# A change to a kernel

A Trainium2 kernel in raw Bass. Each change is traced through the code before it is run; then its result is given, and at the end why.

## The inputs

From the reference program:

~~~python
D_MODEL = 1024
BATCH = 1
SEQ = 256
DEPTH = 2
DEC_BATCH = 8
DEC_SEQ = 4
PAST_LEN = 2048
PAGE_SIZE = 128
N_MIXERS = 2
N_CONV_LAYERS = (DEPTH + N_MIXERS - 1) // N_MIXERS
N_RET_LAYERS = DEPTH // N_MIXERS
CONV_DIM = D_MODEL
CONV_WIDTH = 3
RET_HEADS = 4
RET_DK = D_MODEL // RET_HEADS
RET_DV = 2 * RET_DK
RET_CHUNK = 128
ROPE_BASE = 10000.0
N_MEM = 256
XA_HEADS = 4
XA_DIM = D_MODEL // XA_HEADS
XA_WIDTH = XA_HEADS * XA_DIM
N_GROUPS = 4
EXPERTS_PER_GROUP = 8
N_EXPERTS = N_GROUPS * EXPERTS_PER_GROUP
TOP_K_IN_GROUP = 2
EXPERT_FF = 256
EPS = 1e-6
CONV_MIX_W = 3 * CONV_DIM
CONV_IN = CONV_MIX_W + XA_WIDTH
CONV_OUT_IN = CONV_DIM + XA_WIDTH
RET_MIX_W = 2 * RET_HEADS * RET_DK + 2 * RET_HEADS * RET_DV
RET_IN = RET_MIX_W + XA_WIDTH
RET_OUT_IN = RET_HEADS * RET_DV + XA_WIDTH
kernel_name = 'hybrid_conv_retention_hmoe_step'
_drawn_inputs = setup_inputs
def setup_inputs(seed: int = 0) -> dict:
    key = jax.random.key(seed)
    ks = jax.random.split(key, 24)
    f32 = jnp.float32
    def nrm(k, shape, scale):
        return jax.random.normal(k, shape, f32) * scale
    return {
        'x_prompt': nrm(ks[0], (BATCH, SEQ, D_MODEL), 1.0),
        'x_sample': nrm(ks[1], (DEC_BATCH, DEC_SEQ, D_MODEL), 1.0),
        'state_conv': nrm(ks[2], (N_CONV_LAYERS, DEC_BATCH, CONV_WIDTH - 1, CONV_DIM), 1.0),
        'state_ret': nrm(ks[3], (N_RET_LAYERS, DEC_BATCH, RET_HEADS, RET_DK, RET_DV), 0.25),
        'cache_mem_k': nrm(ks[4], (DEPTH, DEC_BATCH, N_MEM, XA_HEADS, XA_DIM), 1.0),
        'cache_mem_v': nrm(ks[5], (DEPTH, DEC_BATCH, N_MEM, XA_HEADS, XA_DIM), 1.0),
        'mem_prompt': nrm(ks[6], (BATCH, N_MEM, D_MODEL), 1.0),
        'norm_mix': 1.0 + nrm(ks[7], (DEPTH, D_MODEL), 0.02),
        'norm_ffn': 1.0 + nrm(ks[8], (DEPTH, D_MODEL), 0.02),
        'mem_norm': 1.0 + nrm(ks[9], (DEPTH, D_MODEL), 0.02),
        'w_mem_kv': nrm(ks[10], (DEPTH, D_MODEL, 2 * XA_WIDTH), D_MODEL ** -0.5),
        'conv_w_in': nrm(ks[11], (N_CONV_LAYERS, D_MODEL, CONV_IN), D_MODEL ** -0.5),
        'conv_w': nrm(ks[12], (N_CONV_LAYERS, CONV_WIDTH, CONV_DIM), CONV_WIDTH ** -0.5),
        'conv_w_out': nrm(ks[13], (N_CONV_LAYERS, CONV_OUT_IN, D_MODEL), CONV_OUT_IN ** -0.5),
        'ret_w_in': nrm(ks[14], (N_RET_LAYERS, D_MODEL, RET_IN), D_MODEL ** -0.5),
        'ret_gn': 1.0 + nrm(ks[15], (N_RET_LAYERS, RET_HEADS * RET_DV), 0.02),
        'ret_w_out': nrm(ks[16], (N_RET_LAYERS, RET_OUT_IN, D_MODEL), RET_OUT_IN ** -0.5),
        'moe_w_group': nrm(ks[17], (DEPTH, D_MODEL, N_GROUPS), D_MODEL ** -0.5),
        'moe_w_router': nrm(ks[18], (DEPTH, D_MODEL, N_EXPERTS), D_MODEL ** -0.5),
        'moe_w_gate_up': nrm(ks[19], (DEPTH, N_EXPERTS, D_MODEL, 2 * EXPERT_FF), D_MODEL ** -0.5),
        'moe_w_down': nrm(ks[20], (DEPTH, N_EXPERTS, EXPERT_FF, D_MODEL), EXPERT_FF ** -0.5),
        'final_norm': 1.0 + nrm(ks[21], (D_MODEL,), 0.02),
    }
def setup_inputs(seed=0):
    import zlib
    import numpy as np
    out = dict(_drawn_inputs(seed))
    spreads = {}
    factors = {'mem_norm': 2.768, 'ret_gn': 3.099, 'final_norm': 2.752}
    for name, (base, spread) in spreads.items():
        noise = np.random.default_rng([zlib.crc32(name.encode()), seed]).standard_normal(out[name].shape)
        drawn = base * np.exp(spread * noise) if base else spread * noise
        out[name] = __import__('jax').numpy.asarray(drawn.astype(out[name].dtype))
    for name, factor in factors.items():
        out[name] = (out[name] * factor).astype(out[name].dtype)
    return out
~~~

## The kernel

This version passes the check below. Parts that the changes do not touch are left out, as marked.

~~~python
from contextlib import ExitStack
import numpy as np
import concourse.bass as bass
from concourse import mybir
F32 = mybir.dt.float32
I32 = mybir.dt.int32
U32 = mybir.dt.uint32
ALU = mybir.AluOpType
ACT = mybir.ActivationFunctionType
AX = mybir.AxisListType
P = 128
D = 1024
# ... lines 13 to 15 left out
T = TP + TD
PAST = 2048
NM = 256
H = 4
# ... lines 20 to 24 left out
SLOT = 4096
R = 7
# ... lines 27 to 44 left out
def pack_sequence(l):
    out = []
    for i in range(PACKS):
        out += [("gu", (l, i, c)) for c in range(4)]
        if l == 0 and i == 0:
            out.append(("kv1", 0))
        if l == 0 and i in MEMORY_IN:
            out.append(("kv1", MEMORY_IN[i]))
# ... lines 53 to 59 stand in the diff
         + [("kc1", c) for c in range(4)] + [("vc1", c) for c in range(4)] + [("rout", c) for c in range(6)])
SEQ = SEQ_A + pack_sequence(0) + SEQ_B + pack_sequence(1)
EXTRA = {("gu", (0, 1, 1)): 0, ("gu", (0, 1, 2)): 4, ("gu", (1, 1, 1)): 1, ("gu", (1, 1, 2)): 2, ("gu", (1, 1, 3)): 3,
# ... lines 63 to 69 left out
                   ("gu", (1, 3, 1)): (("dn", (1, 2, 1)), ("gu", (1, 3, 0)))}
HELD_BEFORE = {("dn", (1, 2, 1)): ("gu", (1, 1, 1)), ("gu", (1, 3, 0)): ("gu", (1, 1, 2)),
               ("dn", (0, 2, 1)): ("gu", (0, 1, 1)), ("dn", (0, 2, 0)): ("gu", (0, 1, 2))}
# ... lines 73 to 79 stand in the diff
def constant_columns():
    cols = [("ident", P), ("ones", P), ("tri", P), ("cos", T), ("sin", T),
            ("decay", H * 2 * P), ("dmask", TD), ("inner", H * NS), ("tail", 2 * H), ("kvm", 2 * H), ("fold", P),
# ... lines 83 to 98 left out
def build(nc, a):
    with ExitStack() as ctx:
# ... lines 101 to 103 left out
        def S(name):
            if name not in sems:
                sems[name] = ctx.enter_context(nc.semaphore(name))
            return sems[name]
# ... lines 108 to 111 left out
        hT_ = sb("hT", KD * T)
        small = sb("small", 64)
        arena = sb("arena", 20992)
        bank = [ctx.enter_context(nc.psum_tensor(f"bank{i}", [P, 512], F32)) for i in range(8)]
        def C(name, rows=P):
            o, w = CC[name]
            return cst[0:rows, o:o + w]
# ... lines 119 to 121 left out
        def ar(off, n):
            return arena[:, off:off + n]
        def v3(ap, k):
            return ap.rearrange("p (k t) -> p k t", k=k)
        def v4(ap, o, k):
            return ap.rearrange("p (o k n) -> p o k n", o=o, k=k)
        HM1, KTO, VO, SQO, CATO, PHO, QMO = 0, 2048, 4096, 6144, 8448, 15360, 18688
        xT, hT = v3(xT_[:, :], KD), v3(hT_[:, :], KD)
# ... lines 130 to 132 left out
        sq = v3(ar(SQO, KD * T), KD)
        cat = v3(ar(CATO, 24 * T), 24)
# ... lines 135 to 137 left out
        qx = v3(ar(PHO, 8 * T), 8)
# ... lines 139 to 146 left out
        kept = v3(ar(PHO + 2752, T), 2)
        u_sb = v3(ar(PHO + 2752 + T, T), 2)
        held = AT[("held", 0)] % R * SLOT
# ... lines 150 to 156 stand in the diff
        stc = v3(ar(PHO + 2304, 128), 8)
        cvp = v3(ar(PHO + 2432, 16), 8)
        cvs = v3(ar(PHO + 2448, 128), 8)
# ... lines 160 to 163 left out
        qTh, kTh = v3(ar(PHO, 576), 2), v3(ar(PHO + 576, 576), 2)
        vtok = v3(ar(PHO + 2304, 1024), 2)
        s1, on = v3(ar(HM1, 1024), 2), v3(ar(HM1 + 1024, 1024), 2)
        ktail, ST = v3(ar(SQO, 512), 2), ar(SQO + 512, 384)
        rot = ar(SQO + 896, 288)
        dec = CATO + 16 * T
        early = v3(ar(CATO + 2048, KD * T), KD)
        cosr, sinr = ar(SQO + 1184, T), ar(SQO + 1472, T)
# ... lines 172 to 174 left out
        th = [ar(SQO + 1184 + 288 * i, T) for i in range(2)]
        bn6, mv, gv = small[:, 36:48], small[:, 48:52], small[:, 52:56]
        idle = small[0:1, 62:63]
        nrm = ar(PHO + 2752, 576)
        ms, rstd = nrm[:, 0:288], nrm[:, 288:576]
        ro = [PHO]
# ... lines 181 to 219 left out
        def landed(eng, name):
            n = AT[name]
            eng.wait_ge(S(f"landed{n % R}"), 16 * LOADS[name])
            return slot(n % R)
        def beside(name):
            half, waves = SLOT // 2, CC["cos"][0]
            return {0: (ar(CATO + 2048, half), ar(CATO + 4096, half)),
# ... lines 227 to 230 left out
                    5: (ar(CATO, 1024), ar(SQO + 768, 1536), ar(QMO + 1472, 512), ar(KTO + 1024, 1024)),
                    6: (ar(CATO, 1024), ar(SQO + 768, 1536), router[:, 0:512], cst[:, waves:waves + 1024]),
                    8: (ar(KTO, SLOT),), 9: (ar(CATO + 2048, SLOT),), 10: (ar(CATO + 2048, SLOT),),
                    11: (hT_[:, 0:half], ar(VO, half))}[EXTRA[name]]
        def first_half():
            waves = CC["cos"][0]
            return ar(PHO + ROUTE + 2304, 1536), cst[:, waves + 1088:waves + 1600]
# ... lines 238 to 245 left out
        def chain(eng, key, ins):
            counts[key] = counts.get(key, 0) + 1
# ... lines 248 to 255 stand in the diff
        DECODE = JOBS.index(None)
        GATE_ORDER = (2, 3, 0, 1)
# ... lines 258 to 263 left out
        def wait_used(eng, name):
# ... lines 265 to 269 left out
            sem, v = {"kv0": ("kv_sum", 2 * (c + 1)), "kv1": ("kv_sum", 8 + 2 * (c + 1)),
                      "cin": ("cin_sum", 7 * c + 6), "rin": ("rin_sum", rin_count(c + 1, 0) if k == "rin" else 0),
                      "held": ("rin_sum", rin_count(RIN_BLOCKS[-1], 7)),
# ... lines 273 to 280 left out
        MIXING = {"c11": 1, "s4": 2, "u3": 3, "c22": 4, "s1": 5, "c21": 6, "s3": 7, "s2": 8, "c12": 9}
        def mixed_by(what, c):
# ... lines 283 to 311 left out
        def out_summed(i, what, c):
            return (0, 3 * 3 + 5 * len(RIN_BLOCKS))[i] + 3 * c + {"s3": 1, "s1": 2, "s4": 3}[what]
        def out_kept(i, c):
            return (CIN_KEPT, CIN_KEPT + 3 + 3 * len(RIN_BLOCKS))[i] + c + 1
        def out_quarter(i, c, q):
            return v4(slot(AT[(("cout", "rout")[i], c)] % R)[:, q * quarter:(q + 1) * quarter], 2, 4)
        def out_turned(i, b):
            at = ((CATO + 16 * T, KTO), (SQO, PHO + ROUTE, CATO))[i][b]
# ... lines 320 to 325 left out
        out_u = (v3(ar(PHO + 2752 + T, T), 2), v3(ar(HM1 + 1024, T), 2))
        def rin_count(c, p):
            return sum(7 if d in RIN_BLOCKS else 4 for d in range(c)) + p
        def rin_mixed(what, c):
            return RIN_FIRST + 4 + 5 * RIN_BLOCKS.index(c) + ("c11", "u3", "c22", "c21", "c12").index(what) + 1
        def rin_kept(what, c):
            return CIN_KEPT + 3 + 3 * RIN_BLOCKS.index(c) + ("p1", "u2", "p5").index(what) + 1
        def rin_summed(what, c):
            return 3 * 3 + 5 * RIN_BLOCKS.index(c) + {"s3": 1, "s2": 3, "s1": 4, "s4": 5}[what]
        def rin_quarter(c, q):
            w = slot(AT[("rin", c)] % R)[:, q * quarter:(q + 1) * quarter]
            return [v3(w[:, 512 * o:512 * o + 512], 4) for o in range(2)]
        def rin_whole(c, q):
# ... lines 339 to 345 stand in the diff
        def cin_banks(c):
            return [v3(bank[4 * (c % 2) + n][:, 0:T], 2) for n in range(4)]
        @block.sync
        def _(sp):
# ... lines 350 to 421 left out
            for name in RING:
# ... lines 423 to 429 left out
                if n >= R:
                    wait_used(sp, RING[n - R])
                if name == ("rin", 1):
                    sp.wait_ge(S("rin_sum"), 1)
# ... lines 434 to 436 left out
                elif name == SPLIT:
                    sp.dma_start(slot(n % R)[:, half:SLOT], src[:, half:SLOT]).then_inc(S(f"landed{n % R}"), 16)
                elif name == RING[-1]:
                    sp.dma_start(slot(n % R)[:, 0:half], src[:, 0:half]).then_inc(S("last_half"), 16)
                    sp.dma_start(slot(n % R)[:, half:SLOT], src[:, half:SLOT]).then_inc(S(f"landed{n % R}"), 16)
                else:
                    sp.dma_start(slot(n % R)[:, 0:src.shape[1]], src).then_inc(S(f"landed{n % R}"), 16)
# ... lines 444 to 448 left out
            for k0, k1 in ((0, 4), (6, 8)):
                sp.wait_ge(S("normed"), NORM_DONE["final"] - KD + k1)
                sp.dma_start(a["out_y"][:, k0:k1], hT[:, k0:k1]).then_inc(S("outputs_stored"), 16)
        @block.tensor
        def _(pe):
# ... lines 454 to 492 left out
            def attention(i):
# ... lines 494 to 506 left out
                def scores(p):
                    h, tb = divmod(p, 2)
                    if p >= 2:
                        pe.wait_ge(S("exp_done"), 9 * i + JOBS.index(p - 2) + 1)
# ... lines 511 to 584 left out
            def project_out(i):
                name, last = ("cout", "rout")[i], OUT_CHUNKS[i] - 1
                top, side, third, fifth = out_banks()
# ... lines 588 to 664 left out
                pe.wait_ge(S("mixing"), tile_done(i, 4 + TOKEN_TILE))
# ... lines 666 to 772 left out
            def experts(L):
# ... lines 774 to 802 left out
                def last_quarters():
                    i = PACKS - 1
                    pe.wait_ge(S("last_half"), 16)
                    down_quarter(0, slot(AT[RING[-1]] % R)).then_inc(S("y_sum"), 1)
                    down_quarter(1, landed(pe, RING[-1])).then_inc(S("y_sum"), 1)
# ... lines 808 to 904 left out
            def project_in(name, c, src, drained):
                outs = rin_banks(c) if name == "rin" else [bank[4 * (c % 2) + o][:, 0:T] for o in range(4)]
                w = landed(pe, (name, c)).rearrange("p (o k n) -> p o k n", o=4, k=KD)
                for o in range(4):
                    drained(c, o)
                    for k in range(KD):
                        if src is early and o == 0:
                            pe.wait_ge(S("early"), k + 1)
                        mm = pe.matmul(outs[o], w[:, o, k, :], src[:, k, :],
                                       start=(k == 0), stop=(k == KD - 1))
                    mm.then_inc(S(name + "_sum"), 1)
                    if src is early and o == 1:
                        norm_sum("mix1", T)
# ... lines 918 to 938 left out
            def conv_in(c):
                top, side, third, fifth = cin_banks(c)
# ... lines 941 to 943 left out
                if c >= 2:
                    pe.wait_ge(S("mixing"), mixed_by("c12", c - 2))
# ... lines 946 to 963 left out
            pe.wait_ge(S("mixing"), mixed_by("c12", 6))
# ... lines 965 to 972 left out
            def state_quad(h, n):
                half, dt = divmod(n, 2)
                pe.wait_ge(S("kvar_ready"), 2 * h + half + 1)
                pe.wait_ge(S("r_vdec"), h + 1)
                if n == 0 and h < H - 1:
                    pe.wait_ge(S("mixing"), rin_mixed("c12", 3 * h + 3))
                elif n == 0:
                    pe.wait_ge(S("d_odec"), H)
                    pe.wait_ge(S("r_head"), H)
                    pe.wait_ge(S("d_ocr"), H)
                for j in range(4):
                    if n:
                        pe.wait_ge(S("d_state"), 16 * h + 4 * (n - 1) + j + 1)
                    g = slice(32 * j, 32 * j + 32)
                    pe.matmul(quad_banks(h)[j][:, :], kvar[half][g, dt * P:(dt + 1) * P], vdec[g, :],
                              start=True, stop=True).then_inc(S("d_add"), 1)
            def block_product(out, w, x, first):
# ... lines 990 to 993 left out
                mm.then_inc(S("rin_sum"), 1)
            def block_in(c, begins, between, later=lambda n: None):
                top, side, third, fifth = block_banks(c)
                landed(pe, ("rin", c))
                begins("top")
                block_product(top, rin_quarter(c, 0), hT[:, 0:4, 0:half_t], True)
                begins("side")
                block_product(side, rin_quarter(c, 1), hT[:, 4:8, 0:half_t], True)
                begins("third")
                pe.wait_ge(S("mixing"), RIN_FIRST + 4)
                pe.wait_ge(S("sums"), rin_summed("s3", c))
                block_product(third, rin_quarter(c, 2), turned_[2], True)
                pe.wait_ge(S("sums"), rin_summed("s2", c))
                pe.wait_ge(S("kept"), rin_kept("p1", c))
                block_product(top, second_w, turned_[1], False)
                between()
                begins("fifth")
                pe.wait_ge(S("sums"), rin_summed("s1", c))
                block_product(fifth, first_w, turned_[0], True)
                later(0)
                pe.wait_ge(S("mixing"), rin_mixed("c11", c))
                block_product(side, rin_quarter(c, 3), turned_[3], True)
                later(1)
                pe.wait_ge(S("sums"), rin_summed("s4", c))
                pe.wait_ge(S("kept"), rin_kept("u2", c))
                block_product(top, rin_quarter(c, 1), hT[:, 4:8, half_t:T], False)
            def query_begins(h):
                def begins(what):
                    if what == "top":
                        pe.wait_ge(S("mixing"), rin_mixed("c12", 3 * h + 2))
                    elif what == "side":
                        pe.wait_ge(S("mixing"), rin_mixed("c21", 3 * h + 2))
                    else:
                        pe.wait_ge(S("r_s1out"), 2 * h + (1 if what == "third" else 2))
                return begins
            def gate_begins(h):
                def begins(what):
                    if what == "top" and h:
                        pe.wait_ge(S("d_state"), 16 * (h - 1) + 13)
                    elif what == "side" and h:
                        pe.wait_ge(S("d_state"), 16 * (h - 1) + 14)
# ... lines 1035 to 1040 left out
            def fold_outputs(h):
                pe.wait_ge(S("mixing"), rin_mixed("c22", 3 * h + 2))
                pe.wait_ge(S("kept"), rin_kept("p5", 3 * h + 2))
# ... lines 1044 to 1047 left out
            def values(h):
# ... lines 1049 to 1051 left out
                for b in range(2):
                    if h and b:
                        pe.wait_ge(S("r_head"), h)
                    for k in range(KD):
                        mm = pe.matmul(bank[4 + b][:, :], hT[:, k, b * P:(b + 1) * P], w[:, k, :],
                                       start=(k == 0), stop=(k == KD - 1))
                        if k == KD - 1:
                            mm.then_inc(S("rin_sum"), 1)
# ... lines 1060 to 1065 left out
                mm.then_inc(S("rin_sum"), 2)
# ... lines 1067 to 1097 left out
            def retention(h):
                pe.wait_ge(S("r_ktail"), 2 * h + 2)
                if h:
                    pe.wait_ge(S("d_state"), 16 * h)
# ... lines 1102 to 1114 left out
            def cross_states(h):
                pe.wait_ge(S("mixing"), rin_mixed("u3", 3 * h + 2))
# ... lines 1117 to 1128 left out
            def turn_outputs(h):
                for c in range(2):
                    pe.wait_ge(S("r_normed"), 2 * h + c + 1)
                    for e in range(4):
                        mm = pe.transpose(bank[5 + c][:, e * P:(e + 1) * P], on[:, c, e * P:(e + 1) * P], C("ident"))
                    mm.then_inc(S("r_oturn"), 1)
            QUAD_AFTER = {(0, 7): 0, (1, 3): 1, (1, 7): 2}
            project_in("rin", 0, early, lambda c, o: None)
            pe.wait_ge(S("normed"), NORM_DONE["mix1"])
            for h in range(H):
                values(h)
                keys_and_scores(h)
                block_in(3 * h + 2, gate_begins(h), lambda: retention(h))
                cross_states(h)
                turn_outputs(h)
                if h < H - 1:
# ... lines 1145 to 1162 stand in the diff
            project_out(1)
            route(1)
            experts(1)
        @block.scalar
        def _(act):
            def squares(name, src, n, ready):
# ... lines 1169 to 1177 left out
                act.activation(ms[:, 0:n], bank[7][:, 0:n], ACT.Sqrt, scale=1.0 / D, bias=G("eps")) \
                   .then_inc(S("ms_out"), 1)
            def rows_out(i, k):
# ... lines 1181 to 1183 left out
                if k >= KD - 2:
                    act.activation(htok3[:, P * (k % 2):P * (k % 2) + P], bank[5 + 2 * (k % 2)][:, 2 * P:3 * P], ACT.Copy)
                act.activation(htok_[:, 0:2, k * P:(k + 1) * P], v3(bank[5 + 2 * (k % 2)][:, 0:2 * P], 2), ACT.Copy) \
                   .then_inc(S("htok_out"), 1)
            def keep_out(i):
                top, side, third, fifth = out_banks()
                for c in range(OUT_CHUNKS[i] - 1):
# ... lines 1191 to 1193 left out
                    act.activation(out_u[i], top, ACT.Copy).then_inc(S("kept"), 1)
            def residual_squares(i):
                keep_out(i)
                for k in range(KD):
                    if k:
                        rows_out(i, k - 1)
                    if k == KD - 1:
                        act.wait_ge(S("partial"), (KD - 1) * (i + 1))
                        act.activation(lpart[0:NG + NE, :], bank[6][0:NG + NE, 0:T], ACT.Copy) \
                           .then_inc(S("partial_out"), 1)
                    act.wait_ge(S("mixing"), tile_done(i, k))
                    act.activation(sq[:, k, :], xT[:, k, :], ACT.Square).then_inc(S("squared"), 1)
            def memory_kv():
                for j in (2, 3):
                    act.wait_ge(S("kv_sum"), j + 1)
                    act.activation(KT[:, 2 * j:2 * j + 2, :], v3(bank[j][:, :], 2), ACT.Copy).then_inc(S("kt_out"), 1)
            def memory_ahead(*js):
                for j in js:
# ... lines 1212 to 1218 left out
                    act.activation(dst, v3(bank[KV_BANKS[1][j]][:, :], 2), ACT.Copy) \
# ... lines 1220 to 1224 left out
            def keep(c, what):
                top, side, third, fifth = block_banks(c)
                act.wait_ge(S("rin_sum"), rin_count(c, {"p1": 1, "u2": 4, "p5": 5}[what]))
                if what == "p1" and c != RIN_BLOCKS[0]:
# ... lines 1229 to 1235 stand in the diff
                if h:
                    act.wait_ge(S(f"state_stored{f}"), 16 * h)
                act.dma_start(a["out_rs"][2 * h + f], slot(AT[("st", 2 * h + f)] % R)) \
                    .then_inc(S(f"state_stored{f}"), 16)
            def attention(i):
                act.wait_ge(S("normed"), NORM_DONE[f"mix{i}"])
                act.activation(idle, G("eps")[0:1, :], ACT.Exp)
                def exponential(q):
# ... lines 1244 to 1247 left out
                    act.activation(Pm[q % 2], src[:, 0:NM], ACT.Exp, bias=nb_[:, q:q + 1], scale=1.0 / 16,
                                   accum_out=rs[:, q:q + 1]).then_inc(S("exp_done"), 1)
                def turned(q):
# ... lines 1251 to 1254 left out
                    act.activation(PT[h % 2][:, :, tb * P:(tb + 1) * P], v3(bank[3 + q % 2][:, 0:256], 2), ACT.Copy) \
# ... lines 1256 to 1268 left out
                act.activation(od, bank[7][:, 0:NM], ACT.Copy).then_inc(S("od_out"), 1)
            def route(i):
                act.wait_ge(S("ffn_sums"), i + 1)
                act.activation(ms3, token_bank[:, 0:3], ACT.Identity, scale=1.0 / D, bias=G("eps")).then_inc(S("ms_tok"), 1)
# ... lines 1273 to 1275 left out
                for b, rows in ((2, htok3), (0, htok[0]), (1, htok[1])):
                    act.activation(rows, rows, ACT.Copy, scale=rstd3[:, b:b + 1]).then_inc(S("htok_scaled"), 1)
                act.wait_ge(S("gate_maxima"), 2 * i + 1)
                act.wait_ge(S("chosen"), 2 * i + 2)
                for b in range(3):
                    act.activation(g4[:, b, :], lg4[:, b, :], ACT.Exp, bias=ng[:, b:b + 1],
                                   scale=rstd3[:, b:b + 1], accum_out=gs[:, b:b + 1]).then_inc(S("gate_exps"), 1)
                act.wait_ge(S("gate_maxima"), 2 * i + 2)
                for b in range(3):
                    act.activation(e8[:, b, :], em8[:, b, :], ACT.Exp, bias=ne[:, b:b + 1],
                                   scale=rstd3[:, b:b + 1], accum_out=es[:, b:b + 1]).then_inc(S("gate_exps"), 1)
            def experts(L):
# ... lines 1288 to 1292 left out
                def turned_out(i):
                    act.wait_ge(S("xg_turned"), 2 * PACKS * L + 2 * i + 1)
                    act.activation(xgT[:, 0:4, :], v3(bank[0][:, :], 4), ACT.Copy).then_inc(S("xt_out_a"), 1)
                picked_out(0)
                turned_out(0)
                for i in range(PACKS):
# ... lines 1299 to 1302 left out
                    act.activation(tg, bank[2][:, 0:FF], ACT.Tanh, scale=0.5).then_inc(S("tanh"), 1)
# ... lines 1304 to 1312 left out
                    act.activation(GT, bank[7][:, 0:T], ACT.Copy).then_inc(S("gt_out"), 1)
# ... lines 1314 to 1316 left out
                    act.activation(yo[:, 0:512], bank[5][:, :], ACT.Copy).then_inc(S("y_out_a"), 1)
                if L == 1:
                    act.activation(idle, G("eps")[0:1, :], ACT.Sqrt)
                    for k in range(KD):
                        if k == 4:
                            act.wait_ge(S("y_sum"), 4 * PACKS + 1)
                            act.activation(yo[:, 768:1024], bank[5][:, 0:256], ACT.Copy).then_inc(S("y_out_a"), 1)
                        act.wait_ge(S("y_added"), KD * PACKS + KD * (PACKS - 1) + k + 1)
                        act.activation(hT[:, k, :], xT[:, k, :], ACT.Square).then_inc(S("squared"), 1)
                with act.If(more > 0):
                    with act.Fori(0, more) as p:
                        with act.Fori(0, PACKS) as i:
                            it = p * PACKS + i
                            act.wait_ge(S(f"spill_pe{L}"), it * STEP_PE + SPILL_PE["gate_up"])
                            act.activation(tg, bank[2][:, 0:FF], ACT.Tanh, scale=0.5).then_inc(S(f"spill_tanh{L}"), 1)
                            act.wait_ge(S(f"spill_dve{L}"), it * STEP_DVE + SPILL_DVE["added"])
                    if L == 1:
# ... lines 1334 to 1336 left out
                        for k in range(KD):
                            act.activation(hT[:, k, :], xT[:, k, :], ACT.Square).then_inc(S("spill_squared"), 1)
# ... lines 1339 to 1344 left out
            for c in range(8):
                top, side, third, fifth = cin_banks(c)
                act.wait_ge(S("cin_sum"), 7 * c + 1)
                if c:
                    act.wait_ge(S("mixing"), mixed_by("c12", c - 1))
                act.activation(kept, top, ACT.Copy).then_inc(S("kept"), 1)
                act.wait_ge(S("cin_sum"), 7 * c + 4)
                act.activation(u_sb, top, ACT.Copy).then_inc(S("kept"), 1)
                act.wait_ge(S("cin_sum"), 7 * c + 5)
                act.wait_ge(S("mixing"), mixed_by("c11", c))
                act.activation(kept, fifth, ACT.Copy).then_inc(S("kept"), 1)
                act.wait_ge(S("mixing"), mixed_by("c22", c))
                act.wait_ge(S("mixing"), mixed_by("c21", c))
                act.activation(qx[:, c, :], z[:, 3, :], ACT.Copy).then_inc(S("qx_out0"), 1)
# ... lines 1359 to 1364 left out
            for h in range(H):
                c = 3 * h + 1
                for q in range(2):
                    act.wait_ge(S("rin_sum"), rin_count(c, q + 1))
                    act.activation(vtok[:, q, :], bank[4 + q][:, :], ACT.Copy).then_inc(S("r_vtok"), 1)
                act.wait_ge(S("rin_sum"), rin_count(c, 4))
                act.activation(ocr, bank[6][:, :], ACT.Copy).then_inc(S("r_vpart"), 1)
                if h:
                    store_state(h - 1, 0)
                act.wait_ge(S("r_vfold"), h + 1)
                act.activation(vdec, bank[6][:, :], ACT.Copy).then_inc(S("r_vdec"), 1)
                c = 3 * h + 2
                keep(c, "p1")
                keep(c, "u2")
                if h:
                    store_state(h - 1, 1)
                for dt in range(2):
# ... lines 1382 to 1384 left out
                    act.activation(s1[:, dt, :], bank[2 + dt][:, :], ACT.Copy).then_inc(S("r_s1out"), 1)
                keep(c, "p5")
                for n, o in enumerate(GATE_ORDER):
# ... lines 1388 to 1395 stand in the diff
                c = 3 * h + 3
                keep(c, "p1")
                keep(c, "u2")
                act.wait_ge(S("d_fold"), h + 1)
                g = slice(32 * h, 32 * h + 32)
                act.activation(odec[g, :], bank[4][g, :], ACT.Copy).then_inc(S("d_odec"), 1)
                keep(c, "p5")
# ... lines 1403 to 1414 stand in the diff
            experts(1)
            act.wait_ge(S("final_sum"), 1)
            act.activation(ms, bank[7][:, 0:T], ACT.Sqrt, scale=1.0 / D, bias=G("eps")).then_inc(S("ms_out"), 1)
            act.wait_ge(S("normed"), NORM_DONE["final"] - 2)
            act.dma_start(a["out_y"][:, 4:6], hT[:, 4:6]).then_inc(S("outputs_stored"), 16)
        @block.vector
        def _(dve):
# ... lines 1422 to 1520 left out
            def scale(i, o):
                dve.wait_ge(S("mixing"), tile_done(i, o))
                dve.tensor_scalar(hT[:, o, :], xT[:, o, :], G(f"ffn{i}")[:, o:o + 1], None, ALU.mult) \
                   .then_inc(S("scaled"), 1)
            def residual(i):
                V_(dve.memset(lg4, 0.0))
                top, side, third, fifth = out_banks()
                for c in range(OUT_CHUNKS[i] - 1):
# ... lines 1529 to 1536 left out
                    dve.wait_ge(S("proj"), projected(i, c, OUT_PRODUCT["p1"]))
# ... lines 1538 to 1546 left out
                    dve.tensor_tensor(out_u[i], out_u[i], third, ALU.add).then_inc(S("mixing"), 1)
# ... lines 1548 to 1552 left out
                    dve.wait_ge(S("proj"), projected(i, c, OUT_PRODUCT["p5"]))
# ... lines 1554 to 1579 left out
            def route(i):
# ... lines 1581 to 1591 left out
                for b in range(3):
                    dve.max(em8[:, b, :], lemf[:, b, :]).then_inc(S("top"), 1)
                for b in range(3):
                    dve.wait_ge(S("top"), 3 * i + b + 1)
# ... lines 1596 to 1746 left out
            def group_norm(srcs, dests, ready, h):
# ... lines 1748 to 1755 left out
                for q in range(n):
                    dve.tensor_scalar(dests[q], srcs[q], mv[:, 2 * q:2 * q + 1], gv[:, 2 + q:3 + q],
                                      ALU.subtract, ALU.mult).then_inc(S("r_normed"), 1)
            def states_out(h, n):
# ... lines 1760 to 1763 left out
                for j in range(4):
                    dve.wait_ge(S("d_add"), 16 * h + 4 * n + j + 1)
                    dve.scalar_tensor_tensor(out=st[:, j, dt, :], in0=st[:, j, dt, :],
                                             scalar=float(np.exp(NS * LOGG[h])), in1=quad_banks(h)[j][:, :],
                                             op0=ALU.mult, op1=ALU.add).then_inc(S("d_state"), 1)
# ... lines 1769 to 1795 left out
                dve.tensor_tensor(sums[0], cin_quarter(c, 2), cin_quarter(c, 3), ALU.add).then_inc(S("mixing"), 1)
# ... lines 1797 to 1800 left out
                dve.tensor_tensor(sums[1], sums[0], cin_quarter(c, 0), ALU.subtract).then_inc(S("mixing"), 1)
            def outputs(c):
                top, side, third, fifth = cin_banks(c)
                dve.wait_ge(S("cin_sum"), 7 * c + 2)
                dve.wait_ge(S("kept"), 3 * c + 1)
                dve.tensor_tensor(z[:, 0:2, 0:half_t], kept, side, ALU.add).then_inc(S("mixing"), 1)
# ... lines 1807 to 1809 left out
                dve.tensor_tensor(sums[2], cin_quarter(c, 1), sums[1], ALU.subtract).then_inc(S("mixing"), 1)
                dve.wait_ge(S("cin_sum"), 7 * c + 4)
                dve.wait_ge(S("kept"), 3 * c + 2)
                dve.tensor_tensor(u_sb, u_sb, third, ALU.add).then_inc(S("mixing"), 1)
                dve.wait_ge(S("mixing"), mixed_by("u3", c))
# ... lines 1815 to 1817 left out
                dve.tensor_tensor(z[:, 2:4, half_t:T], u_sb, fifth, ALU.add).then_inc(S("mixing"), 1)
# ... lines 1819 to 1821 left out
                dve.tensor_tensor(z[:, 2:4, 0:half_t], u_sb, side, ALU.add).then_inc(S("mixing"), 1)
# ... lines 1823 to 1825 left out
                dve.tensor_tensor(z[:, 0:2, half_t:T], kept, top, ALU.add).then_inc(S("mixing"), 1)
# ... lines 1827 to 1829 left out
            def convolve(c):
# ... lines 1831 to 1833 left out
                dve.wait_ge(S("mixing"), mixed_by("c12", c))
# ... lines 1835 to 1847 left out
                dve.wait_ge(S("mixing"), mixed_by("c21", c))
                dve.tensor_tensor(cat[:, c, :], y, z[:, 2, :], ALU.mult).then_inc(S("conv_out"), 1)
# ... lines 1850 to 1877 left out
            for k in range(KD):
                dve.tensor_tensor(hT[:, k, :], early[:, k, :], rstd, ALU.mult).then_inc(S("normed"), 1)
            def token_blocks():
                dve.wait_ge(S("normed"), NORM_DONE["mix1"])
                dve.tensor_tensor(turned_[2], late_t[:, 4:8], late_t[:, 0:4], ALU.subtract).then_inc(S("mixing"), 1)
                dve.tensor_tensor(turned_[0], late_t[:, 0:4], early_t[:, 0:4], ALU.subtract).then_inc(S("mixing"), 1)
                dve.wait_ge(S("mixing"), RIN_FIRST + 2)
                dve.tensor_tensor(turned_[1], late_t[:, 4:8], turned_[0], ALU.subtract).then_inc(S("mixing"), 1)
                dve.wait_ge(S("mixing"), RIN_FIRST + 3)
# ... lines 1887 to 1892 stand in the diff
                dve.wait_ge(S("rin_sum"), rin_count(c, 4))
                dve.wait_ge(S("kept"), rin_kept("u2", c))
# ... lines 1895 to 1900 stand in the diff
                dve.wait_ge(S("rin_sum"), rin_count(c, 6))
# ... lines 1902 to 1907 stand in the diff
                V_(dve.tensor_tensor(rot, x[:, 1, :], C("sin"), ALU.mult))
                V_(dve.tensor_tensor(rot2, x[:, 0, :], C("sin"), ALU.mult))
                V_(dve.tensor_tensor(x[:, 0, :], x[:, 0, :], C("cos"), ALU.mult))
# ... lines 1911 to 1913 left out
            def rope(h):
                if h:
                    dve.wait_ge(S("r_gg"), 4 * h)
                    first_outputs(3 * h)
                    later_outputs(3 * h)
                    dve.wait_ge(S("mixing"), rin_mixed("c21", 3 * h))
                    rope_in_place(kTh)
                    last_output(3 * h)
                    dve.wait_ge(S("mixing"), rin_mixed("c12", 3 * h))
                    rope_in_place(qTh)
                else:
                    bk = rin_banks(0)
                    dve.wait_ge(S("turned_cos"), 2)
                    for n, dst in ((0, qTh), (2, kTh)):
                        dve.wait_ge(S("rin_sum"), rin_count(0, n + 2))
# ... lines 1929 to 1943 left out
            def gate(h, n):
                o = 4 * h + GATE_ORDER[n]
                dve.wait_ge(S("r_tanh"), 4 * h + n + 1)
# ... lines 1947 to 1949 left out
            for h in range(H):
# ... lines 1951 to 1969 left out
                first_outputs(3 * h + 2)
                group_norm([bank[5][:, :], bank[6][:, :]], [on[:, 0, :], on[:, 1, :]],
                           lambda q: dve.wait_ge(S("r_o"), 2 * h + q + 1), h)
                later_outputs(3 * h + 2)
                last_output(3 * h + 2)
# ... lines 1975 to 1977 left out
                for q in range(2):
                    dve.wait_ge(S("r_oturn"), 2 * h + q + 1)
                    dst = cat[:, 4 * h:4 * h + 4, q * P:(q + 1) * P]
# ... lines 1981 to 1985 left out
            first_outputs(12)
            states_out(H - 1, 0)
            later_outputs(12)
            states_out(H - 1, 1)
            last_output(12)
# ... lines 1991 to 1996 stand in the diff
                ins = dve.tensor_tensor(dst, dst, bank[7][:, e * P:(e + 1) * P].rearrange("p (h t) -> p h t", h=H),
                                        ALU.mult)
# ... lines 1999 to 2006 stand in the diff
            experts(1)
            norm("final", xT, ((hT, "final"),), T)
        @block.gpsimd
        def _(pool):
# ... lines 2011 to 2020 left out
            def other_sums(i, c):
                pool.wait_ge(S("proj"), projected(i, c, OUT_PRODUCT["p1"]))
# ... lines 2023 to 2057 left out
            def block_sums(c):
                landed(pool, ("rin", c))
                before = RIN_BLOCKS[RIN_BLOCKS.index(c) - 1] if c != RIN_BLOCKS[0] else None
                pool.tensor_tensor(rin_whole(c, 2), rin_whole(c, 0), rin_whole(c, 2), ALU.subtract) \
                    .then_inc(S("sums"), 1)
                if before:
                    pool.wait_ge(S("rin_sum"), rin_count(before, 4))
                pool.wait_ge(S("sums"), rin_summed("s3", c))
                for o in range(2):
                    pool.tensor_tensor(second_w[o], rin_quarter(c, 3)[o], rin_quarter(c, 2)[o], ALU.subtract) \
                        .then_inc(S("sums"), 1)
                if before:
                    pool.wait_ge(S("rin_sum"), rin_count(before, 5))
                pool.wait_ge(S("sums"), rin_summed("s2", c))
                for o in range(2):
                    ins = pool.tensor_tensor(first_w[o], second_w[o], rin_quarter(c, 0)[o], ALU.add)
                ins.then_inc(S("sums"), 1)
            def last_sum(c):
                pool.wait_ge(S("rin_sum"), rin_count(c, 2))
                for o in range(2):
                    ins = pool.tensor_tensor(rin_quarter(c, 1)[o], rin_quarter(c, 1)[o], second_w[o], ALU.subtract)
                ins.then_inc(S("sums"), 1)
            pool.wait_ge(S("mixing"), RIN_FIRST + 4)
            for h in range(H):
                pool.wait_ge(S("roped"), h + 1)
                block_sums(3 * h + 2)
                last_sum(3 * h + 2)
                pool.wait_ge(S("r_var"), h + 1)
                pool.tensor_tensor(gv[:, 0:2], mv[:, 1:4:2], C("neghalf")[:, 0:2], ALU.pow).then_inc(S("r_pow"), 1)
                pool.wait_ge(S("r_s1out"), 2 * h + 2)
# ... lines 2088 to 2095 stand in the diff
            pool.wait_ge(S("mixer_stored"), 32)
            pool.wait_ge(S("mixer_stored"), 32 + 16 * H)
            pool.wait_ge(S("keys_stored0"), 16)
# ... lines 2099 to 2114 left out
def constants():
# ... lines 2116 to 2121 left out
    put("ident", np.eye(P))
# ... lines 2123 to 2172 left out
    o["rin"] = tiles(np.concatenate(heads + [w[:, 6144:]], 1), KD, 4)
# ... lines 2174 to 2217 left out
~~~

## The check

Each version is built for the chip and then run in the instruction-level simulator with its race detector on. The run must end, and the outputs must be finite and agree with the reference within bounds. A version can fail by a data race, a semaphore race, a deadlock, NaN or inf, wrong values, a read of memory that it has not written, or a refusal by the build. The simulator fills memory that was never written with NaN and refuses most reads of bytes that still belong to an earlier tile.

## Change 1, to the kernel above

~~~diff
--- before.py
+++ after.py
@@ -53,7 +53,7 @@
         out += [("dn", (l, i, n)) for n in range(2)]
     return out
 HOLD = 3
-RIN_BLOCKS = (2, 3, 5, 6, 8, 9, 11, 12)
+RIN_BLOCKS = (2, 3, 5, 6, 8, 9, 11, 12, 13)
 SEQ_B = ([("rin", 0)]
          + [x for h in range(H) for x in [("rin", 3 * h + c) for c in (1, 2, 3)] + [("st", 2 * h + f) for f in range(2)]]
          + [("rin", 13)]
@@ -73,7 +73,7 @@
 SPLIT = ("gu", (1, 2, 0))
 RING = [name for name in SEQ if name not in EXTRA]
 for held in range(HOLD + 1):
-    RING.insert(RING.index(("rin", 0)) + 1 + R * held, ("held", held))
+    RING.insert(RING.index(("rin", 2)) + R * held, ("held", held))
 AT = {name: n for n, name in enumerate(RING)}
 LOADS = {name: sum(1 for m in range(n % R, n + 1, R) if RING[m][0] != "held") for n, name in enumerate(RING)}
 SPILL_AT = {("dn", (l, PACKS - 1, 1)): l for l in range(2)}
@@ -150,7 +150,7 @@
         turned_ = [v3(ring[:, held + 2 * T * i:held + 2 * T * i + 2 * T], 4) for i in range(4)]
         first_w = [v3(ring[:, held + 8 * T + 512 * o:held + 8 * T + 512 * o + 512], 4) for o in range(2)]
         second_w = [v3(ring[:, held + 8 * T + 1024:held + 8 * T + 1536], 4), v3(ar(SQO + 1760, 512), 4)]
-        zr = v3(ar(PHO, 4 * T), 4)
+        zr_, last_queries = v3(ar(PHO, 4 * T), 4), v3(ar(PHO + 4 * T, 4 * T), 4)
         kept_r, u_r, rot2 = v3(ar(PHO + 4 * T, T), 2), v3(ar(PHO + 5 * T, T), 2), ar(PHO + 6 * T, T)
         full = [ar(SQO + 576 + 306 * i, 306) for i in range(2)]
         yc = [ar(SQO + 1188 + 288 * i, T) for i in range(2)]
@@ -248,8 +248,7 @@
             ins.then_inc(S(key), 1)
             eng.wait_ge(S(key), counts[key])
         def rin_banks(c):
-            return [bank[b][:, 0:T] for b in ((0, 1, 2, 3), None, (0, 1, 0, 1))[c % 3]] if c < 13 else \
-                [bank[b][:, 0:T] for b in (2, 3, 1, 0)]
+            return [bank[b][:, 0:T] for b in ((0, 1, 2, 3), None, (0, 1, 0, 1))[c % 3]]
         X_BANKS = (0, 1, 5, 6)
         SPREAD = ((2, 3, 4), (0, 1, 4))
         JOBS = (0, 1, None, 2, 3, 4, 5, 6, 7)
@@ -339,7 +338,13 @@
             return slot(AT[("rin", c)] % R)[:, q * quarter:(q + 1) * quarter]
         def quad_banks(h):
             return bank[4:8] if h == H - 1 else bank[0:4]
+        def block_out(c):
+            return last_queries if c == 13 else zr_
+        def block_kept(c):
+            return [v3(ar(SQO + 1184 + 288 * n, T), 2) for n in range(2)] if c == 13 else [kept_r, u_r]
         def block_banks(c):
+            if c == 13:
+                return [v3(bank[b][:, 0:T], 2) for b in (3, 0, 2, 1)]
             return [v3(bank[b][:, 0:T], 2) for b in ((0, 1, 7, 4) if c % 3 == 2 else (0, 1, 2, 3))]
         def cin_quarter(c, q):
             return v4(slot(AT[("cin", c)] % R)[:, q * quarter:(q + 1) * quarter], 2, 4)
@@ -1145,18 +1150,21 @@
                     block_in(3 * h + 3, query_begins(h), lambda: fold_outputs(h))
                 else:
                     block_in(3 * h + 3, query_begins(h), lambda: fold_outputs(H - 1), lambda n: state_quad(H - 1, n))
-            def last_drained(c, o):
-                pe.wait_ge(S("mixing"), rin_mixed(("u3", "c22", "c21", "c12")[o], 12))
-                if o < 2:
-                    state_quad(H - 1, 2 + o)
-                if o == 2:
-                    pe.wait_ge(S("r_normed"), 9)
-                    pe.wait_ge(S("d_state"), 16 * H)
-                    for e in range(4):
-                        mm = pe.transpose(bank[7][:, e * P:(e + 1) * P], on[:, 0, e * P:(e + 1) * P], C("ident"))
-                    mm.then_inc(S("r_oturn"), 1)
-            project_in("rin", 13, hT, last_drained)
-            pe.wait_ge(S("qx_out1"), 4)
+            def last_begins(what):
+                if what == "top":
+                    pe.wait_ge(S("mixing"), rin_mixed("c22", 12))
+                    state_quad(H - 1, 2)
+                elif what == "side":
+                    pe.wait_ge(S("mixing"), rin_mixed("c12", 12))
+                    state_quad(H - 1, 3)
+            def turn_decode():
+                pe.wait_ge(S("r_normed"), 9)
+                pe.wait_ge(S("d_state"), 16 * H)
+                for e in range(4):
+                    mm = pe.transpose(bank[7][:, e * P:(e + 1) * P], on[:, 0, e * P:(e + 1) * P], C("ident"))
+                mm.then_inc(S("r_oturn"), 1)
+            block_in(13, last_begins, turn_decode)
+            pe.wait_ge(S("mixing"), rin_mixed("c22", 13))
             pe.wait_ge(S("d_state"), 64)
             pe.wait_ge(S("d_out"), 1)
             attention(1)
@@ -1229,7 +1237,7 @@
                     act.wait_ge(S("mixing"), rin_mixed("c12", RIN_BLOCKS[RIN_BLOCKS.index(c) - 1]))
                 if what == "p5":
                     act.wait_ge(S("mixing"), rin_mixed("c11", c))
-                act.activation(u_r if what == "u2" else kept_r, fifth if what == "p5" else top, ACT.Copy) \
+                act.activation(block_kept(c)[what == "u2"], fifth if what == "p5" else top, ACT.Copy) \
                    .then_inc(S("kept"), 1)
             def store_state(h, f):
                 act.wait_ge(S("d_state"), 16 * h + 8 * (f + 1))
@@ -1388,8 +1396,8 @@
                     act.wait_ge(S("mixing"), rin_mixed("c21" if o >= 2 else "c12", c))
                     if 4 * h + n >= 2:
                         act.wait_ge(S("r_gate"), 4 * h + n - 1)
-                    act.activation(th[n % 2], zr[:, o, :], ACT.Tanh, scale=0.5).then_inc(S("r_tanh"), 1)
-                    act.activation(cat[:, 4 * h + o, :], zr[:, o, :], ACT.Copy,
+                    act.activation(th[n % 2], zr_[:, o, :], ACT.Tanh, scale=0.5).then_inc(S("r_tanh"), 1)
+                    act.activation(cat[:, 4 * h + o, :], zr_[:, o, :], ACT.Copy,
                                    scale=G("gn")[:, 4 * h + o:4 * h + o + 1]).then_inc(S("r_gg"), 1)
                 act.wait_ge(S("d_cross"), h + 1)
                 act.activation(ocr, bank[7][:, :], ACT.Copy).then_inc(S("d_ocr"), 1)
@@ -1403,12 +1411,10 @@
                 if h == 0:
                     store_memory()
             store_state(H - 1, 0)
-            act.wait_ge(S("mixing"), rin_mixed("c12", 12))
-            for o in range(4):
-                act.wait_ge(S("rin_sum"), rin_count(13, o + 1))
-                act.activation(qx[:, 4 + o, :], rin_banks(13)[o], ACT.Copy).then_inc(S("qx_out1"), 1)
-                if o == 1:
-                    store_state(H - 1, 1)
+            keep(13, "p1")
+            keep(13, "u2")
+            store_state(H - 1, 1)
+            keep(13, "p5")
             attention(1)
             residual_squares(1)
             route(1)
@@ -1887,6 +1893,7 @@
                 dve.tensor_tensor(turned_[3], early_t[:, 4:8], turned_[1], ALU.subtract).then_inc(S("mixing"), 1)
             def first_outputs(c):
                 top, side, third, fifth = block_banks(c)
+                zr, (kept_r, u_r) = block_out(c), block_kept(c)
                 dve.wait_ge(S("rin_sum"), rin_count(c, 2))
                 dve.wait_ge(S("kept"), rin_kept("p1", c))
                 dve.tensor_tensor(zr[:, 0:2, 0:half_t], kept_r, side, ALU.add).then_inc(S("mixing"), 1)
@@ -1895,6 +1902,7 @@
                 dve.tensor_tensor(u_r, u_r, third, ALU.add).then_inc(S("mixing"), 1)
             def later_outputs(c):
                 top, side, third, fifth = block_banks(c)
+                zr, (kept_r, u_r) = block_out(c), block_kept(c)
                 dve.wait_ge(S("kept"), rin_kept("p5", c))
                 dve.wait_ge(S("mixing"), rin_mixed("u3", c))
                 dve.tensor_tensor(zr[:, 2:4, half_t:T], u_r, fifth, ALU.add).then_inc(S("mixing"), 1)
@@ -1902,6 +1910,7 @@
                 dve.tensor_tensor(zr[:, 2:4, 0:half_t], u_r, side, ALU.add).then_inc(S("mixing"), 1)
             def last_output(c):
                 top, side, third, fifth = block_banks(c)
+                zr, (kept_r, u_r) = block_out(c), block_kept(c)
                 dve.wait_ge(S("rin_sum"), rin_count(c, 7))
                 dve.tensor_tensor(zr[:, 0:2, half_t:T], kept_r, top, ALU.add).then_inc(S("mixing"), 1)
             def rope_in_place(x):
@@ -1991,6 +2000,7 @@
             states_out(H - 1, 2)
             group_norm([odec], [on[:, 0, :]], lambda q: dve.wait_ge(S("d_odec"), H), H)
             states_out(H - 1, 3)
+            first_outputs(13)
             dve.wait_ge(S("r_oturn"), 9)
             for e in range(4):
                 dst = cat[:, 0:16, TP:T].rearrange("p (h e) t -> p h e t", e=4)[:, :, e, :]
@@ -1999,8 +2009,9 @@
                 if e < 3:
                     V_(ins)
             ins.then_inc(S("d_out"), 1)
-            dve.wait_ge(S("qx_out1"), 4)
-            dve.wait_ge(S("mixing"), rin_mixed("c12", 12))
+            later_outputs(13)
+            last_output(13)
+            dve.wait_ge(S("mixing"), rin_mixed("c12", 13))
             attention(1, 16)
             residual(1)
             route(1)
@@ -2088,8 +2099,10 @@
                 pool.dma_start(a["out_rp"][h], s1).then_inc(S("mixer_stored"), 16)
                 block_sums(3 * h + 3)
                 last_sum(3 * h + 3)
+            block_sums(13)
             pool.wait_ge(S("r_var"), H + 1)
             pool.tensor_tensor(gv[:, 0:1], mv[:, 1:2], C("neghalf")[:, 0:1], ALU.pow).then_inc(S("r_pow"), 1)
+            last_sum(13)
             route(1)
             experts(1)
             pool.wait_ge(S("outputs_stored"), 32 + 48)
~~~

### Trace

1. The hunks in order.
 - `RIN_BLOCKS` gains 13.
 - The `("held", n)` entries move from just after `("rin", 0)` to just before `("rin", 2)`.
 - `zr` becomes `zr_` at PHO..PHO+1152, and `last_queries` is PHO+1152..PHO+2304.
 - `rin_banks` loses its case for 13.
 - `block_out`, `block_kept` and `block_banks(13)` = banks 3, 0, 2, 1 are new.
 - PE: `last_drained` and `project_in` are replaced by `last_begins`, `turn_decode` and `block_in(13)`.
 - ACT: `keep` uses `block_kept`, and three `keep(13, ...)` replace four copies with `qx_out1`.
 - DVE: the three output functions pick buffers by c, and run for 13 around the decode turn.
 - Pool: `block_sums(13)` and `last_sum(13)`.

2. Counts. `rin_count(13, p)` sums 7 for d in `RIN_BLOCKS` and 4 otherwise over d < 13. Adding 13 leaves that prefix alone. Block 13 yields products top 1, side 2, third 3, top 4, fifth 5, side 6, top 7 through `block_product`, and the waits (`keep`: 1, 4, 5; DVE: 2, 4, 6, 7) fit. `wait_used` for "rin" is `rin_count(c + 1, 0)`, which now counts 7 for d = 13, and "held" uses `rin_count(RIN_BLOCKS[-1], 7)`, now block 13's end. Offsets for the output projection use `len(RIN_BLOCKS)`: mixing and sums rise by 5, kept by 3. Block 13 makes five mixing increments (c11, u3, c22, c21, c12), three kept and five sums (s3, two for s2, s1, s4). `tile_done` and `MIXING` bases are partly left out, so whether each is written with `len(RIN_BLOCKS)` cannot be read; `out_summed` and `out_kept` are.

3. Ring positions. `SEQ_B` begins rin 0, then for h = 0: rin 1, rin 2, rin 3, st 0, st 1. Before, held 0 sat right after rin 0, so at n0+1 with rin 1 at n0+2. The new order is rin 0, rin 1, held 0, rin 2, and later held entries follow every 7. Does `RING.index(("rin", 2)) + R * held` stay right as entries are inserted? For held = 0 it inserts at rin 2's index p, and rin 2 becomes p+1. For held = 1 the index is then p+1, giving p+1+7 = p+8.

4. Was the old expression fixed? `RING.index(("rin", 0)) + 1 + R * held` used an anchor in front of the inserted entry, so it stayed p, p+7, p+14, p+21. The new anchor rin 2 sits behind held 0. Inserts go to p, p+1+7 = p+8, p+1+14 = p+15, p+1+21 = p+22. Modulo 7 the first is p and the rest are p+1. Do the held entries then share one slot? No: held 0 takes p % 7, and held 1, 2, 3 take (p+1) % 7, which is rin 2's slot.

5. What does that do? `held = AT[("held", 0)] % R * SLOT` puts `turned_`, `first_w` and part of `second_w` in slot p % 7. The entry at p+7 is now an ordinary load. From p: held0, rin2, rin3, st0, st1, rin4, rin5, then at p+7 rin6, with held1 at p+8, provided no hidden line alters `SEQ`. So rin 6 is loaded into slot p % 7.

6. Is there a guard? In the `sp` loop, n = p+7 calls `wait_used(sp, RING[p])`, that is the entry ("held", 0). Its value is `("rin_sum", rin_count(RIN_BLOCKS[-1], 7))` = `rin_count(13, 7)`, the end of block 13's products. Lines 423 to 429 are left out; they may skip held names by `name[0] == "held"`, but rin 6 is not held, so the shown `if n >= R: wait_used(sp, RING[n - R])` runs for it.

7. Follow that wait. sync stops before loading rin 6 until `rin_sum` reaches the last product of block 13. PE, at h = 1, runs `values(1)` on rin 4, `block_in(5)`, then `block_in(6, query_begins(1), ...)`, whose `landed(pe, ("rin", 6))` waits for `S("landed{p%7}")` at `16 * LOADS[...]`. `LOADS` counts non-held entries in that slot, so it needs rin 6's own DMA. PE cannot reach block 13 and `rin_sum` cannot reach `rin_count(13, 7)`. sync waits on PE and PE waits on sync: a cycle with no way out.

8. Could the wait be smaller? In the old layout the first ordinary entry in that slot came after held 3, at p+28, by which time the last block would be done; the value's meaning is "no use until the blocks end". The text of the dict entry is printed in full for "held". Lines 265 to 269 might special-case a name with `HELD_BEFORE` or `SPILL_AT`, neither of which names held; an earlier return for held would instead let rin 6 overwrite `turned_[...]` while blocks use it.

9. Correction check on the count in step 5: `HOLD = 3`, so `range(4)` inserts four. Does insertion of held 1 at p+8 fall after rin 6? List indices with held 0 in: p held0, p+1 rin2, p+2 rin3, p+3 st0, p+4 st1, p+5 rin4, p+6 rin5, p+7 rin6. Inserting at p+8 leaves p+7 as rin 6. EXTRA's names are partly out of sight, but its printed keys are expert loads; even were one of these elsewhere, some real load occupies p+7, because only held entries are exempt.

10. Other places, briefly. Banks for 13: top 3 waits for c22 of block 12, where fifth is bank 3, and c22 is the read `u_r, fifth`. Side 0 waits for c12 of 12, which reads bank 0. Third is 2 and fifth 1, read by block 12's u3 and c21, both earlier on DVE than the awaited c12 (whose increments accumulate on one counter). `state_quad(3, ...)` uses banks 4 to 7, disjoint.

11. `last_queries` is PHO+1152..2304, overlapping `kept_r`, `u_r`, which are PHO+1152..1728. `first_outputs(13)` writes it after block 12's `last_output` on DVE, and after `keep(13, "p1")`, which waits for c12 of block 12. `qx[:, 4:8]` is the same 1152..2304 region, matching attention's queries. The kept pair for 13 at SQO+1184..1760 ends where `second_w[1]` begins, and `th` there was last read by the h = 3 gates, before block 12's ropeless outputs on DVE.

12. PE's wait on `qx_out1` becomes `rin_mixed("c22", 13)`; increments come in the order c11, u3, then later outputs, so attention's later query reads depend on waits left out. This is met only after block 13 and so is never reached.

13. Weighing: the certain fault is the shifting anchor. sync holds rin 6 for block 13's end while PE needs rin 6 to get there, on every schedule. If a hidden line exempted held predecessors, rin 6 would overwrite the turned activations instead, a race. The forecast is a deadlock.

Verdict before the run: it deadlocks (chance of passing: 4 in 100).

### Result

The version deadlocked.

~~~text
DeadlockException: Deadlock detected!
simulate(): machine quiescent with 43 timeline(s) still parked — deadlock:
  core 0 I-325: parked on SemWait { wait: SyncWait { sync_type: semaphore, id: 137, ant_name: Some("rin_sum"), wait_mode: sem_ge_imm, wait_value: Some(83), wait_reg: None }, receive_overhead_ns: 0 }
  core 0 I-3410: parked on SemWait { wait: SyncWait { sync_type: semaphore, id: 115, ant_name: Some("landed5"), wait_mode: sem_ge_imm, wait_value: Some(192), wait_reg: None }, receive_overhead_ns: 29 }
  core 0 I-6457: parked on SemWait { wait: SyncWait { sync_type: semaphore, id: 216, ant_name: Some("d_cross"), wait_mode: sem_ge_imm, wait_value: Some(2), wait_reg: None }, receive_overhead_ns: 8 }
[cut]
~~~

## Trying a fix

Steps 3 to 7 hold: 83 is `rin_count(13, 7)`, sync's wait before reloading the held slot; `landed5` at 192 is likely rin 6's load; `d_cross` follows; the rest is cut. An anchor before the insertions restores spacing. Separately, PE's c22 wait covers neither c21's bank 0 nor c12's queries.

~~~diff
--- before.py
+++ after.py
@@ -74,5 +74,5 @@
 RING = [name for name in SEQ if name not in EXTRA]
 for held in range(HOLD + 1):
-    RING.insert(RING.index(("rin", 2)) + R * held, ("held", held))
+    RING.insert(RING.index(("rin", 1)) + 1 + R * held, ("held", held))
 AT = {name: n for n, name in enumerate(RING)}
 LOADS = {name: sum(1 for m in range(n % R, n + 1, R) if RING[m][0] != "held") for n, name in enumerate(RING)}
@@ -1165,5 +1165,5 @@
                 mm.then_inc(S("r_oturn"), 1)
             block_in(13, last_begins, turn_decode)
-            pe.wait_ge(S("mixing"), rin_mixed("c22", 13))
+            pe.wait_ge(S("mixing"), rin_mixed("c12", 13))
             pe.wait_ge(S("d_state"), 64)
             pe.wait_ge(S("d_out"), 1)
~~~

The held entries land at p, p+7, p+14 and p+21, one slot. Its next real load is at p+28, a memory value chunk needed only after block 13, so sync's wait for 83 can end. The c12 wait needs only DVE work that never awaits attention, so it adds no cycle. Left-out bases of `tile_done` and the attention scratch beside block 13's buffers remain the risk. Chance of passing: 77 in 100.

The patched version passed the check.

The run confirms the ring spacing, with nothing given up; the version was not run on a chip. The `c12` hunk, untested alone, guesses that left-out attention waits leave `c21` and `c12` uncovered; no run showed that race, so it may be extra order, giving up PE's earlier start on attention. "needs only DVE work" is wrong: `c12` also needs PE's seventh product and ACT's `keep(13, "p5")`. "likely rin 6's load" is not shown either: the message names a slot and a count, and a state tile behind rin 6 on sync may be what `landed5` stands for.

## Why change 1 failed

Entries that must share a ring slot need positions equal modulo `R`. With a stride of `R` and an anchor looked up again for each entry, no insertion may shift the anchor between two lookups. The old kernel's `RING.index(("rin", 0)) + 1` did, which put the slot's next real load behind the last block's weights. The rule is in the code. A chip would hang too: the Trainium skill's page on hangs lists unsatisfiable semaphore waits.

The trace in hindsight. Steps 4 to 7 decided it. Step 7 stopped PE at block 6's `landed` wait; the parked `d_cross` wait suggests it may have stopped earlier in head 1, likely on a state tile, which is queued on sync behind rin 6; the cut message does not settle this. The result closes the doubt in steps 6 and 8: no left-out line spares the real load. Step 9 could not see all of `EXTRA`, but its argument holds for whichever real load stands at p+7. Step 12 left attention's waits open, and the runs do not settle whether `c22` was enough there. Block 13's banks and buffers were never reached in the first run; the patched version, which keeps them, passes in the simulator.

To carry over. When a loop inserts at fixed strides from a looked-up anchor, check whether an earlier insertion falls before the anchor and shifts it. Then find which real load follows each reserved slot and whether its release wait can be met before that load.
